# A 4096-cubed matrix product followed by a leaky ReLU

A Trainium2 kernel in Tile, and a series of changes to it. Each change is traced through the code, then its result is given.

The kernel multiplies in fp16 over 1024 by 1024 output regions: the first is accumulated block by block, and the other fifteen each take seven Winograd-type products of half-size blocks, built on VectorE from sums of `a` and `b` blocks. TensorE accumulates into eight PSUM banks, ScalarE and VectorE combine the products into `c` tiles, and the finished tiles are stored from the sync queue. In groups 1 to 3 the seventh product of most regions is itself split into quarter products, with operands in `tq` and `sq`. Operands live in pools with few slots per tag (`x` has three, each `b` tag two, `a16` three), and a new tile waits until the last reader of an older one is done. Squares of the inputs are measured along the way, and the result decides at run time whether a plain bf16 product rewrites `out`.

## The reference

~~~python
import numpy as np
def setup_inputs():
    m, k, n = 4096, 4096, 4096
    return {
        "a": np.random.randn(m, k).astype(np.float32),
        "b": np.random.randn(k, n).astype(np.float32),
        "alpha": np.float32(0.01),
    }
def reference(a: np.ndarray, b: np.ndarray, alpha: np.float32) -> np.ndarray:
    x = np.matmul(a, b)
    return np.where(x > 0, x, alpha * x)
import numpy as _np_drawn
_drawn = setup_inputs
def setup_inputs():
    _np_drawn.random.seed(242238721)
    return _drawn()
~~~

## The kernel

This version passes the check below.

~~~python
from contextlib import ExitStack
import concourse.bass as bass
import concourse.tile as tile
from concourse import mybir
from concourse._compat import with_exitstack
from concourse.masks import make_identity
P = 128
DT = mybir.dt.float16
BF16 = mybir.dt.bfloat16
FP32 = mybir.dt.float32
U32 = mybir.dt.uint32
SQUARE = mybir.ActivationFunctionType.Square
I32 = mybir.dt.int32
ADD = mybir.AluOpType.add
SUB = mybir.AluOpType.subtract
MULT = mybir.AluOpType.mult
MAX = mybir.AluOpType.max
MIN = mybir.AluOpType.min
LE = mybir.AluOpType.is_le
GE = mybir.AluOpType.is_ge
X = mybir.AxisListType.X
XY = mybir.AxisListType.XY
KC = 8
KW = KC * P
KU = 4
RUNS = [2, 1]
NT = 512
MT = 4
RM = MT * P
TURNS = [[0], [0, 1], [1, 2, 3], [2, 3]]
CACHED = 2
EVEN = 4.0
GREATEST = 1e7
LEAST = 1.0
@with_exitstack
def kernel_body(
    ctx: ExitStack,
    tc: tile.TileContext,
    a: bass.AP,
    b: bass.AP,
    alpha,
    out: bass.AP,
):
    nc = tc.nc
    M, K = a.shape
    K2, N = b.shape
    assert K == K2 == KU * KW
    alpha = float(alpha)
    G = M // (2 * RM)
    J = N // (2 * NT)
    small_pool = ctx.enter_context(tc.tile_pool(name="small", bufs=1))
    a_pool = ctx.enter_context(tc.tile_pool(name="ablk", bufs=2))
    x_pool = ctx.enter_context(tc.tile_pool(name="x", bufs=3))
    b_pool = ctx.enter_context(tc.tile_pool(name="bblk", bufs=2))
    a16_pool = ctx.enter_context(tc.tile_pool(name="a16", bufs=3))
    c_pool = ctx.enter_context(tc.tile_pool(name="c", bufs=2))
    dram_pool = ctx.enter_context(tc.tile_pool(name="kept", bufs=1, space=bass.MemoryType.DRAM))
    psum_pool = ctx.enter_context(tc.tile_pool(name="psum", bufs=1, space=bass.MemoryType.PSUM))
    ident = small_pool.tile([P, P], DT, name="ident")
    make_identity(nc, ident)
    ctx.enter_context(tc.manual_schedule())
    w = small_pool.tile([P, NT], DT, name="w")
    nc.vector.memset(w, 0.0)
    x = small_pool.tile([P, 8], FP32, name="x")
    nc.vector.memset(x, 0.0)
    b_two = [x_pool.tile([P, KC // 2, 2 * NT], FP32, name="b_in", tag="x") for _ in range(2)]
    b_in = [b_two[c // 4][:, c % 4, :] for c in range(KC)]
    a_in = x_pool.tile([P, MT, KW], FP32, name="a_in", tag="x")
    per = KC // RUNS[0]
    src = b[:per * P, :2 * NT].rearrange("(p c) n -> p c n", p=P)
    half = per * P // 2
    nc.sync.dma_start(a_in[:, 0, :half], a[:P, :half])
    nc.scalar.dma_start(a_in[:, 0, half:2 * half], a[:P, half:2 * half])
    nc.scalar.dma_start(b_in[0][:, :NT], src[:, 0, :NT])
    nc.sync.dma_start(b_in[0][:, NT:], src[:, 0, NT:])
    nc.scalar.activation(x, x, SQUARE)
    wp = psum_pool.tile([P, NT], FP32, name="wp", tag="ps3")
    for _ in range(11):
        nc.tensor.matmul(wp, w[:, :P], w, start=True, stop=True)
    at = {}
    bt = {}
    def new_a(g, h, u):
        if (g, h, u) not in at:
            tag = f"a{h + 1}{u // 2 + 1}"
            at[g, h, u] = a_pool.tile([P, KC // 2, RM, 2], DT, name=tag, tag=tag)
        return at[g, h, u]
    def new_b(j, u, nt):
        if (j, u, nt) not in bt:
            tag = f"b{u // 2 + 1}{nt + 1}"
            bt[j, u, nt] = b_pool.tile([P, KC, NT], DT, name=tag, tag=tag)
        return bt[j, u, nt]
    def load_a(row, k0, kw, tiles, to, dt=DT):
        kc = kw // P
        held = []
        def fetch():
            a16 = a16_pool.tile([P, 4 * tiles, kw // 4], dt, name="a16")
            for q in range(4):
                src = a[row:row + tiles * P, k0 + q * kw // 4:k0 + (q + 1) * kw // 4]
                nc.gpsimd.dma_start(a16[32 * q:32 * q + 32], src.rearrange("(g i) w -> i g w", i=32))
            held.append(a16)
        def turn(t0=0, t1=tiles):
            parts = to(t0, t1)
            n = kc // 2 // len(parts)
            src = (held[0][:, 4 * t0:4 * t1, :].rearrange("p g w -> p (g w)").bitcast(U32)
                   .rearrange("p (g j c) -> p g c j", j=32, c=kc // 2))
            for i, part in enumerate(parts):
                nc.vector.transpose(
                    part.rearrange("p c m e -> p c (m e)").bitcast(U32)
                    .rearrange("p c (g i) -> p g c i", i=32),
                    src[:, :, i * n:(i + 1) * n, :],
                )
        return fetch, turn
    def pieces_a(g, h, u, urgent=False):
        if u >= 2 or g:
            return [whole_half(g, h, mt, u // 2) for mt in range(MT) if u % 2 == 0]
        tiles = 2 * RUNS[u]
        kw = KW // RUNS[u]
        def piece(mt, tiles, r):
            def to(t0, t1):
                rows = slice((mt + t0) * P, (mt + t1) * P)
                return [new_a(g, h, u)[:, r * kw // P // 2:(r + 1) * kw // P // 2, rows, :]]
            row = ((g * 2 + h) * MT + mt) * P
            return load_a(row, u * KW + r * kw, kw, tiles, to)
        pieces = [piece(mt, tiles, r) for mt in range(0, MT, tiles) for r in range(RUNS[u])]
        if urgent:
            pieces[:1] = [piece(mt, 2, 0) for mt in range(0, MT, 2)]
        return pieces
    def whole_half(g, h, mt, half):
        def to(t0, t1):
            rows = slice((mt + t0) * P, (mt + t1) * P)
            return [new_a(g, h, 2 * half + k)[:, :, rows, :] for k in range(2)]
        return load_a(((g * 2 + h) * MT + mt) * P, half * 2 * KW, 2 * KW, 1, to)
    def rows_of(mat, u, c, wide, whole):
        if u >= 2 or whole:
            per = 2 * KC
            k0 = u // 2 * 2 * KW
            c += u % 2 * KC
        else:
            per = KC // RUNS[u]
            k0 = u * KW + c // per * per * P
        return mat[k0:k0 + per * P, :].rearrange("(p c) n -> p c n", p=P)[:, c % per:c % per + wide, :]
    def b_rows(j, u, c, wide, nt=None, whole=False):
        n0 = j * 2 * NT + (nt or 0) * NT
        return rows_of(b[:, n0:n0 + (2 * NT if nt is None else NT)], u, c, wide, whole)
    def load_b(j, u, c, wide, nt):
        nc.gpsimd.dma_start(new_b(j, u, nt)[:, c:c + wide, :], b_rows(j, u, c, wide, nt))
    def place(g, h, mt, j, nt):
        row = ((g * 2 + h) * MT + mt) * P
        col = (j * 2 + nt) * NT
        return out[row:row + P, col:col + NT]
    def plain(t):
        return t.rearrange("p c m e -> p (c m e)").rearrange("p (c m) -> p c m", c=KC)
    def a_cols(t, c, mt, is_plain=False):
        rows = slice(mt * P, (mt + 1) * P)
        return plain(t)[:, c, rows] if is_plain else t[:, c // 2, rows, c % 2]
    def new_bank(i):
        return psum_pool.tile([P, NT], FP32, name="ps", tag=f"ps{i}")
    stats = small_pool.tile([P, 3, 2, 16], FP32, name="stats")
    nc.gpsimd.memset(stats[:, 0], 0.0)
    nc.gpsimd.memset(stats[:, 1], 3e38)
    nc.gpsimd.memset(stats[:, 2], 0.0)
    class Measure:
        def __init__(self, which, parts, pairs, room=None):
            self.which, self.parts, self.pairs, self.room = which, parts, pairs, room
            self.held = []
        def place(self, n):
            if self.room is not None:
                return self.room[:, n]
            return a16_pool.tile([P, 2048], BF16, name="sq", tag="a16")
        def square(self, n):
            to = self.place(n)
            nc.scalar.activation(to, self.parts[n], SQUARE)
            self.held.append(to)
        def begin(self):
            for n in range(3):
                self.square(n)
        def end(self):
            total, *more = self.held
            nc.vector.tensor_add(total, total, more[0])
            self.square(3)
            nc.vector.tensor_add(total, total, more[1])
            nc.vector.tensor_add(total, total, self.held[3])
            fold(self.which, total, self.place(2), self.pairs)
    def fold(which, total, turned, pairs, weight=1.0):
        n = 1024
        nc.vector.tensor_add(total[:, :n], total[:, :n], total[:, n:2 * n])
        if not pairs:
            n = 512
            nc.vector.tensor_add(total[:, :n], total[:, :n], total[:, n:2 * n])
        nc.vector.transpose(turned[:, :n].bitcast(U32), total[:, :n].bitcast(U32))
        r = small_pool.tile([P, 16], FP32, name="r")
        if pairs:
            nc.vector.tensor_reduce(r, turned[:, :n].rearrange("p (b k) -> p b k", k=64), axis=X, op=ADD)
        else:
            nc.vector.tensor_reduce(
                r.rearrange("p (b e) -> p b e", e=2),
                turned[:, :n].rearrange("p (b k e) -> p b e k", k=32, e=2), axis=X, op=ADD)
        if weight != 1.0:
            nc.vector.tensor_scalar(r, r, weight, None, op0=MULT)
        for n, op in enumerate((MAX, MIN, ADD)):
            nc.vector.tensor_tensor(stats[:, n, which], stats[:, n, which], r, op)
    class MeasureFirst(Measure):
        def end(self):
            for pairs, n in ((False, 0), (True, 2)):
                if n:
                    self.square(3)
                total = self.held[n]
                nc.vector.tensor_add(total, total, self.held[n + 1])
                fold(self.which, total, self.held[n + 1], pairs, 2.0)
    def halves(t):
        t = t.rearrange("p x y -> p (x y)") if len(t.shape) == 3 else t.rearrange("p c m e -> p (c m e)")
        return [t[:, :2048], t[:, 2048:]]
    def mm(ps, h, u, mt, nt, c, first, last):
        nc.tensor.matmul(
            ps, a_cols(at[0, h, u], c, mt, (h, u) == (0, 0)), bt[0, u, nt][:, c, :],
            start=first, stop=last,
        )
    steps = [
        (t // 2, t % 2, u, i == 0, i == len(turn) - 1)
        for t, turn in enumerate(TURNS)
        for i, u in enumerate(turn)
    ]
    fetches = []
    turns = []
    new = []
    seen = {0}
    for i, (_, h, u, _, _) in enumerate(steps):
        made = pieces_a(0, h, u, i == 1) if i else []
        more = []
        if u not in seen:
            more = [lambda u=u, c=c, nt=nt: load_b(0, u, c, 2, nt)
                    for c in range(0, KC, 2) for nt in range(2)]
        seen.add(u)
        new.append(bool(more))
        fetches.append([fetch for fetch, _ in made] + more)
        turns.append([turn for _, turn in made])
    part = {}
    stores = []
    def leaky(t):
        nc.vector.scalar_tensor_tensor(t, t, alpha, t, op0=MULT, op1=MAX if alpha <= 1 else MIN)
    def spill(t, h, mt, banks):
        for nt in range(2):
            kept = part[h][:, mt, nt * NT:(nt + 1) * NT]
            if t == 0:
                if nt:
                    nc.vector.tensor_copy(kept, banks[mt, nt])
                else:
                    nc.scalar.copy(kept, banks[mt, nt])
            else:
                nc.vector.tensor_add(kept, banks[mt, nt], kept)
        if t:
            kept = part[h][:, mt, :]
            leaky(kept)
            row = (h * MT + mt) * P
            if h == 0:
                nc.sync.dma_start(out[row:row + P, :2 * NT], kept)
            else:
                stores.append((out[row:row + P, :2 * NT], kept))
    runs = RUNS[0]
    rw = per * P
    a_rounded = a_pool.tile([P, MT, KW], DT, name="a_rounded", tag="a22")
    order = [("b", 0), ("a", 0, 0, 1), ("a", 1, 0, 1), ("a", 2, 0, 1), ("a", 3, 0, 1)]
    order += [("b", 1), ("b", 2), ("a", 0, 1, 2), ("b", 3), ("a", 2, 1, 1), ("a", 3, 1, 1)]
    order += [("b", c) for c in range(4, KC)]
    for what, i, *more in order:
        if what == "a":
            r, tiles = more
            k = slice(r * rw, (r + 1) * rw)
            src = a[i * P:(i + tiles) * P, k].rearrange("(t p) k -> p t k", p=P)
            if (i, r) != (0, 0):
                nc.sync.dma_start(a_in[:, i:i + tiles, k], src)
        elif i:
            nc.sync.dma_start(b_in[i], b_rows(0, 0, i, 1)[:, 0, :])
    a0 = new_a(0, 0, 0)
    both = []
    def round_a(i, r, tiles):
        k = slice(r * rw, (r + 1) * rw)
        nc.vector.tensor_copy(a_rounded[:, i:i + tiles, k], a_in[:, i:i + tiles, k])
    def turn_a(i, r, tiles):
        k = slice(r * rw, (r + 1) * rw)
        shared = r and tiles == 1
        if shared and i == MT - 1:
            turned = both.pop()
        else:
            tag = "ps7" if r else f"ps{4 + i}"
            turned = psum_pool.tile([P, per, 2 if r else 1, P], DT, name="turned", tag=tag)
        if shared and i < MT - 1:
            both.append(turned)
        cols = a_rounded[:, :, k].rearrange("m t (p c) -> m t c p", c=per)
        for t in range(tiles):
            slot = i - (MT - 2) if shared else t
            for c in range(per):
                nc.tensor.transpose(turned[:, c, slot, :], cols[:, i + t, c, :], ident)
        if both:
            return
        first = MT - 2 if shared else i
        to = plain(a0)[:, r * per:(r + 1) * per, first * P:(i + tiles) * P]
        turned = turned.rearrange("p c t m -> p c (t m)")
        copy = nc.vector.tensor_copy if r else nc.scalar.copy
        copy(to, turned)
    def round_b(i):
        for nt, copy in ((0, nc.scalar.copy), (1, nc.vector.tensor_copy)):
            copy(new_b(0, 0, nt)[:, i, :], b_in[i][:, nt * NT:(nt + 1) * NT])
    there = {"a": [], "b": []}
    waiting = []
    late = []
    banks = {}
    open_bank = {"late": False}
    def mm0(mt, c, nt, stop=False):
        if (mt, nt) == (MT - 1, 1) and not open_bank["late"]:
            late.append(c)
            return
        started = (mt, nt) in banks
        if not started:
            banks[mt, nt] = new_bank(2 * mt + nt)
        mm(banks[mt, nt], 0, 0, mt, nt, c, not started, stop)
    def work(keep=0):
        now = waiting[:len(waiting) - keep]
        del waiting[:len(now)]
        for nt in range(2):
            for mt, c in now:
                mm0(mt, c, nt)
    def ahead(n):
        return next(m for m in range(len(order) - n) if order[n + 1 + m][0] == "b")
    round_a(*order[1][1:])
    for n, (what, i, *more) in enumerate(order):
        if what == "a":
            r, tiles = more
            if n > 1:
                round_a(i, r, tiles)
            turn_a(i, r, tiles)
            work(2 if r and ahead(n) else 0)
            there["a"] += [(i + t, r) for t in range(tiles)]
            waiting += [(i + t, c) for t in range(tiles) for c in there["b"] if c // per == r]
        else:
            round_b(i)
            work()
            there["b"].append(i)
            waiting += [(mt, i) for mt, r in there["a"] if i // per == r]
            if n < len(order) - 1:
                work(2 if ahead(n) else 1)
        if (what, i) == ("b", 3):
            nc.gpsimd.tensor_copy(x[:, :1], new_b(0, 0, 0)[:, 3, :1])
        if (what, i) == ("a", MT - 1) and more[0]:
            open_bank["late"] = True
            for c in late:
                mm0(MT - 1, c, 1)
    room = x_pool.tile([P, 4, KC // 2 * RM], BF16, name="room", tag="x")
    part[0] = x_pool.tile([P, MT, 2 * NT], FP32, name="part", tag="x")
    for fetch in fetches[1]:
        fetch()
    for nt in range(2):
        for mt, c in waiting:
            mm0(mt, c, nt, stop=c == KC - 1)
    turns[1][0](0, 1)
    for mt in range(MT):
        spill(0, 0, mt, banks)
        if mt == 0:
            turns[1][0](1, 2)
    turns[1][1]()
    turns[1][2]()
    for fetch in fetches[2]:
        fetch()
    for i in range(1, len(steps)):
        t, h, u, first, last = steps[i]
        head = 0 if not new[i] else KC // 2 if last else KC
        groups = [([(mt, c) for c in range(head) for mt in range(MT)], None)]
        if i == 1:
            head = KC // RUNS[u]
            groups = [([(mt, c) for mt in range(MT) for c in range(head)], None)]
        groups += [([(mt, c) for c in range(head, KC)], mt if last else None) for mt in range(MT)]
        following = turns[i + 1] if i + 1 < len(steps) else []
        where = [0, 3] if len(following) < 4 else range(4)
        if i > 1 and i + 1 < len(steps):
            for fetch in fetches[i + 1]:
                fetch()
        if i == 5:
            for u, nt in ((u, nt) for u in range(2) for nt in range(2)):
                for c in range(0, KC, 4):
                    load_b(1, u, c, 4, nt)
        t, h, u, first, last = steps[i]
        if first:
            banks = {(mt, nt): new_bank(2 * mt + nt) for mt in range(MT) for nt in range(2)}
            if h not in part:
                part[h] = x_pool.tile([P, MT, 2 * NT], FP32, name="part", tag="x")
        for g, (todo, leaves) in enumerate(groups):
            for mt, c in todo:
                for nt in range(2):
                    mm(banks[mt, nt], h, u, mt, nt, c, first and c == 0, last and c == KC - 1)
            for piece, turn in enumerate(following):
                if where[piece] == g:
                    turn()
            if leaves is not None:
                spill(t, h, leaves, banks)
        if i == 5:
            first_measure = Measure(0, halves(at[0, 1, 0]) + halves(at[0, 1, 1]), True, room)
            first_measure.begin()
        if i == 6:
            first_measure.end()
    kept = dram_pool.tile([2, KU * KW, NT], DT, name="kept")
    regions = [(0, j) for j in range(1, J)]
    regions += [(g, j) for g in range(1, G) for j in ([2, 0, 3, 1] if g == 2 else [2, 0, 1, 3])]
    def fetch_b(i, quads):
        if i >= len(regions):
            return
        for half, nt in quads:
            for u in (2 * half, 2 * half + 1):
                fetch_unit(i, u, nt)
    def fetch_unit(i, u, nt):
        g, j = regions[i]
        half = u // 2
        t = b_pool.tile([P, KC, NT], DT, name="b", tag=f"b{half + 1}{nt + 1}")
        have_b[i, u, nt] = t
        if g and j == CACHED:
            nc.sync.dma_start(t, rows_of(kept[nt], u, 0, KC, True))
        else:
            for c in range(0, KC, 4):
                nc.gpsimd.dma_start(t[:, c:c + 4, :], b_rows(j, u, c, 4, nt, g > 0))
            if j == CACHED:
                wide = KC // (RUNS + [1, 1])[u]
                for c in range(0, KC, wide):
                    nc.sync.dma_start(rows_of(kept[nt], u, c, wide, False), t[:, c:c + wide, :])
    have_b = {(0, u, nt): bt[1, u, nt] for u in range(2) for nt in range(2)}
    s = {}
    whole_s = {}
    first_a = at[0, 0, 0]
    def flat(t):
        if t is first_a:
            return plain(t).rearrange("p (c e) m -> p c m e", e=2)
        return t.rearrange("p c m e -> p (c m e)")
    def like(t, other):
        return t if other is first_a else t.rearrange("p c m e -> p (c m e)")
    def a_sum(to, x0, x1, op):
        if x0 is first_a or x1 is first_a:
            f = lambda t: flat(t) if t is first_a else t
        else:
            f = flat
        nc.vector.tensor_tensor(f(to), f(x0), f(x1), op)
    def new_s(g, name):
        t = whole_s[g, name] = x_pool.tile([P, 2, KC // 2, RM, 2], DT, name=name, tag="x")
        for k in range(2):
            s[g, name, k] = t[:, k]
        return t
    def sum_a(g, name):
        blk = lambda h, half, k: at[g, h, 2 * half + k]
        if name != "s3" and (g, name, 0) not in s:
            new_s(g, name)
        for k in range(2):
            if name == "s1":
                a_sum(s[g, "s1", k], blk(1, 0, k), blk(1, 1, k), ADD)
            elif name == "s2":
                a_sum(s[g, "s2", k], s[g, "s1", k], blk(0, 0, k), SUB)
            elif name == "s3":
                s[g, "s3", k] = blk(1, 0, k)
                a_sum(s[g, "s3", k], blk(0, 0, k), blk(1, 0, k), SUB)
            else:
                a_sum(s[g, "s4", k], blk(0, 1, k), s[g, "s2", k], SUB)
    def operand(g, name, k):
        if name[0] == "s":
            return s[g, name, k]
        return at[g, int(name[1]) - 1, 2 * (int(name[2]) - 1) + k]
    def b_sum(to, x0, x1, op):
        f = lambda t: t.rearrange("p c n -> p (c n)")
        nc.vector.tensor_tensor(f(to), f(x0), f(x1), op)
    def measure(i, which, x, y, room=None):
        if which:
            tiles = [have_b[i, 2 * x + k, y] for k in range(2)]
        else:
            tiles = [at[regions[i][0], x, 2 * y + k] for k in range(2)]
        parts = halves(tiles[0]) + halves(tiles[1])
        if tiles[0] is first_a:
            return MeasureFirst(which, parts, None)
        return Measure(which, parts, not which, room)
    def judge():
        ends = small_pool.tile([P, 3, 2], FP32, name="ends")
        for n, op in enumerate((MAX, MIN, ADD)):
            nc.vector.tensor_reduce(ends[:, n], stats[:, n], axis=X, op=op)
        lines = dram_pool.tile([P, 6], FP32, name="lines")
        nc.sync.dma_start(lines, ends.rearrange("p n w -> p (n w)"))
        line = a16_pool.tile([1, P * 6], FP32, name="line", tag="a16")
        nc.sync.dma_start(line, lines.rearrange("p k -> (p k)").rearrange("(o k) -> o k", o=1))
        by = line.rearrange("o (p n w) -> o n w p", n=3, w=2)
        most, least, total, ok, more = (
            small_pool.tile([1, 2], FP32, name=name) for name in ("most", "least", "total", "ok", "more"))
        for t, n, op in ((most, 0, MAX), (least, 1, MIN), (total, 2, ADD)):
            nc.vector.tensor_reduce(t, by[:, n], axis=X, op=op)
        nc.vector.tensor_scalar(more, least, EVEN, None, op0=MULT)
        nc.vector.tensor_tensor(ok, most, more, LE)
        for t, limit, op in ((most, GREATEST, LE), (least, LEAST, GE), (total, 1e30, LE)):
            nc.vector.tensor_scalar(more, t, limit, None, op0=op)
            nc.vector.tensor_tensor(ok, ok, more, MULT)
        good = small_pool.tile([1, 1], I32, name="good")
        nc.vector.tensor_tensor(good, ok[:, :1], ok[:, 1:], MULT)
        return good
    A11, A12, A22 = (0, 0, 0), (0, 0, 1), (0, 1, 1)
    B11, B12, B21, B22 = ((1, half, nt) for half in range(2) for nt in range(2))
    MEASURED = {
        (0, 1): (None, [A11], B12, B11), (0, 2): (B21, [B22, A22], B12, A12),
        (1, 2): (None, [A11], None, None), (1, 0): (B21, [B22, A12], None, None),
        (1, 1): (B21, [B22, A22], None, None),
        (2, 2): (None, [A11], None, None), (2, 0): (A12, [], None, None),
        (2, 3): (B21, [B22, A22], None, None),
        (3, 2): (None, [A11], None, None), (3, 0): (A12, [A22], None, None),
    }
    EARLY = {(1, 1): B11, (2, 0): B11, (2, 3): B11, (3, 0): B12, (3, 1): B12}
    PRODUCTS = [("a11", 0, 0), ("a12", 1, 0), ("s2", 0, 0), ("s3", 0, 1), ("s1", 0, 0), ("a22", 1, 0), ("s4", 1, 1)]
    HALF = NT // 2
    kept_s = dram_pool.tile([4, P, KC * HALF], DT, name="kept_s")
    kept_s2 = dram_pool.tile([P, 2 * KC * RM], DT, name="kept_s2")
    side = 0
    def quarter_a(t):
        return t.rearrange("p (c m e) -> p c m e", m=HALF, e=2)
    def rooms(i):
        two = x_pool.tile([P, 2, 2, KC * HALF], DT, name="q", tag="x")
        two = [two[:, 0], two[:, 1]]
        three = [a16_pool.tile([P, KC * HALF], DT, name="sq4", tag="a16") for _ in range(3)]
        tq = {2: two[0][:, 0], 1: two[0][:, 1], 4: two[1][:, 0]}
        sq = {1: three[0], 2: three[1], 3: three[2], 4: two[1][:, 1]}
        return tq, sq
    def quarters_b(i):
        return {(k, n): have_b[i, 2 + k, 1][:, :, n * HALF:(n + 1) * HALF] for k in range(2) for n in range(2)}
    def quarters_s4(g):
        return {(h, k): s[g, "s4", k][:, :, h * HALF:(h + 1) * HALF, :] for h in range(2) for k in range(2)}
    def sums_b(i, tq):
        y = quarters_b(i)
        f = lambda n: tq[n].rearrange("p (c n) -> p c n", n=HALF)
        tt = nc.vector.tensor_tensor
        tt(y[0, 1], y[1, 1], y[0, 1], SUB)
        tt(f(2), y[0, 1], y[0, 0], ADD)
        tt(f(1), y[1, 1], f(2), SUB)
        tt(f(4), y[1, 0], f(2), SUB)
    def sums_s4(g, sq):
        x = {key: q.rearrange("p c m e -> p c (m e)") for key, q in quarters_s4(g).items()}
        f = lambda n: sq[n].rearrange("p (c m) -> p c m", m=2 * HALF)
        tt = nc.vector.tensor_tensor
        tt(f(1), x[1, 0], x[1, 1], ADD)
        tt(f(2), f(1), x[0, 0], SUB)
        tt(f(3), x[0, 0], x[1, 0], SUB)
        tt(f(4), x[0, 1], f(2), SUB)
        for n in range(4):
            nc.sync.dma_start(kept_s[n], sq[n + 1])
    def next_a(g, h, half):
        made = [p for k in range(2) for p in pieces_a(g, h, 2 * half + k)]
        return made
    for i, (g, j) in enumerate(regions):
        final = i == len(regions) - 1
        turning = i + 1 < len(regions) and regions[i + 1][0] != g
        B = lambda half, nt, k: have_b[i, 2 * half + k, nt]
        ybank = 0 if i % 2 == 0 else 4
        zbank = 4 - ybank
        def product(n, banks, first):
            name, half, nt = PRODUCTS[n]
            todo = [(k, c) for k in range(2) for c in range(KC)]
            order = [(mt, k, c) for k, c in todo for mt in range(MT)]
            if final and n == 6:
                order = [(mt, k, c) for mt in range(MT) for k, c in todo]
            for mt, k, c in order:
                t = operand(g, name, k)
                nc.tensor.matmul(
                    banks[mt], a_cols(t, c, mt, t is first_a), B(half, nt, k)[:, c, :],
                    start=first and (k, c) == (0, 0), stop=(k, c) == (1, KC - 1), skip_group_check=not first,
                )
        def new_c(side):
            pairs = [c_pool.tile([P, 2, NT], FP32, name="c", tag=f"c{side}") for _ in range(2)]
            return pairs, [pairs[mt // 2][:, mt % 2, :] for mt in range(MT)]
        def keep(banks, side):
            _, kept = new_c(side)
            for mt in range(MT):
                nc.scalar.copy(kept[mt], banks[mt])
            return kept
        def quarters_product(i, y, acc, other, tq, sq):
            pairs, kept = new_c(side)
            block = lambda r, n: pairs[r][:, :, n * HALF:(n + 1) * HALF]
            b = quarters_b(i)
            x = quarters_s4(g)
            f = lambda n: tq[n].rearrange("p (c n) -> p c n", n=HALF)
            into = lambda bank: [bank[:, m * HALF:(m + 1) * HALF] for m in range(2)]
            onto = lambda r, n: [y[2 * r + m][:, n * HALF:(n + 1) * HALF] for m in range(2)]
            pair = lambda bank: bank.rearrange("p (m n) -> p m n", m=2)
            def part(xq, yq, to, first=False):
                for c in range(KC):
                    for m in range(2):
                        rows = slice(m * P, (m + 1) * P)
                        nc.tensor.matmul(
                            to[m], xq[:, c // 2, rows, c % 2], yq[:, c, :],
                            start=first and (c, m) == (0, 0), stop=c == KC - 1, skip_group_check=True,
                        )
            part(x[0, 1], b[1, 0], onto(0, 0))
            part(x[0, 0], b[0, 0], into(acc), True)
            nc.scalar.copy(block(0, 0), pair(acc))
            part(quarter_a(sq[4]), b[1, 1], onto(0, 1))
            part(quarter_a(sq[2]), f(2), into(acc))
            nc.scalar.copy(block(0, 1), pair(acc))
            part(quarter_a(sq[1]), f(1), into(other), True)
            nc.vector.tensor_add(block(0, 1), pair(other), block(0, 1))
            part(quarter_a(sq[3]), b[0, 1], into(acc))
            for n in (1, 0):
                nc.scalar.copy(block(1, n), pair(acc))
            nc.vector.tensor_add(block(1, 1), pair(other), block(1, 1))
            part(x[1, 1], f(4), onto(1, 0))
            for mt in range(MT):
                nc.vector.tensor_add(kept[mt], y[mt], kept[mt])
            return kept
        def add(acc, banks):
            for mt in range(MT):
                nc.vector.tensor_add(acc[mt], banks[mt], acc[mt])
        def leave(acc, h, nt):
            for mt in range(MT):
                leaky(acc[mt])
                nc.sync.dma_start(place(g, h, mt, j, nt), acc[mt])
        if i == 0:
            for u, nt in ((2, 0), (2, 1), (3, 0), (3, 1)):
                fetch_unit(0, u, nt)
            for to, kept_part in stores:
                nc.gpsimd.dma_start(to, kept_part)
            sum_a(g, "s1")
            sum_a(g, "s2")
        coming = {}
        if turning:
            for h in range(2):
                for half in range(2):
                    coming[h, half] = next_a(g + 1, h, half)
        def fetch_a(h, half, some=slice(None)):
            if turning:
                for fetch, turn in coming[h, half][some]:
                    fetch()
                    turn()
        y = [new_bank(ybank + mt) for mt in range(MT)]
        z = [new_bank(zbank + mt) for mt in range(MT)]
        middle, late_ones, fifth, sixth = MEASURED.get((g, j), (None, [], None, None))
        middle = middle and measure(i, *middle)
        late_ones = [measure(i, *x) for x in late_ones]
        first_of_group = i == 0 or regions[i - 1][0] != g
        in_quarters = g > 0 and not turning and not final
        early = measure(i, *EARLY[g, j]) if (g, j) in EARLY else None
        if early:
            early.begin()
        if first_of_group and g:
            nc.sync.dma_start(kept_s2, whole_s[g, "s2"].rearrange("p k c m e -> p (k c m e)"))
        product(0, y, True)
        if early:
            early.end()
        if middle:
            middle.begin()
        u1 = keep(y, side)
        for k in range(2):
            b_sum(B(0, 1, k), B(1, 1, k), B(0, 1, k), SUB)
            b_sum(B(0, 0, k), B(0, 1, k), B(0, 0, k), ADD)
        if middle:
            middle.end()
        fetch_a(0, 0)
        product(1, z, True)
        add(u1, z)
        if first_of_group:
            sum_a(g, "s3")
        leave(u1, 0, 0)
        for k in range(2):
            b_sum(B(1, 0, k), B(1, 0, k), B(0, 0, k), SUB)
        if not g:
            fetch_a(0, 1)
        product(2, y, False)
        if late_ones:
            late_ones[0].begin()
        u2 = keep(y, 1 - side)
        for k in range(2):
            b_sum(B(0, 0, k), B(1, 1, k), B(0, 0, k), SUB)
        if g:
            fetch_a(0, 1)
        if first_of_group:
            sum_a(g, "s4")
        if late_ones:
            late_ones[0].end()
        z = [new_bank(zbank + mt) for mt in range(MT)]
        product(3, z, True)
        v = keep(z, side)
        fetch_b(i + 1, [(0, 1)])
        fetch_a(1, 0)
        for m in late_ones[1:]:
            m.begin()
            m.end()
        if in_quarters:
            tq, sq = rooms(i)
            if first_of_group:
                sums_s4(g, sq)
            else:
                for n in (4, 2, 1, 3):
                    nc.sync.dma_start(sq[n], kept_s[n - 1])
            if len(late_ones) < 2:
                sums_b(i, tq)
        product(4, y, False)
        a21 = None
        if turning:
            new_s(g + 1, "s1")
            t = new_s(g + 1, "s2").rearrange("p k c m e -> p (k c m e)").bitcast(BF16)
            a21 = measure(i + 1, 0, 1, 0, t.rearrange("p (n w) -> p n w", n=4))
            a21.begin()
        add(v, y)
        leave(v, 1, 1)
        if in_quarters and len(late_ones) == 2:
            sums_b(i, tq)
        if a21:
            a21.end()
        if fifth:
            fifth = measure(i + 1, *fifth)
            fifth.begin()
            fifth.end()
        fetch_b(i + 1, [(0, 0)])
        if final:
            good = judge()
        product(5, z, False)
        fetch_b(i + 1, [(1, 0)])
        add(u2, z)
        fetch_a(1, 1, slice(3))
        leave(u2, 1, 0)
        if sixth:
            sixth = measure(i + sixth[0], *sixth)
            sixth.begin()
            sixth.end()
        fetch_a(1, 1, slice(3, None))
        if turning:
            for name in ("s1", "s2"):
                sum_a(g + 1, name)
        if in_quarters:
            kept_c = quarters_product(i, y, new_bank(zbank + 2), new_bank(zbank + 3), tq, sq)
            fetch_b(i + 1, [(1, 1)])
            t = new_s(g, "s2")
            nc.sync.dma_start(t.rearrange("p k c m e -> p (k c m e)"), kept_s2)
            leave(kept_c, 0, 1)
        else:
            product(6, y, False)
            fetch_b(i + 1, [(1, 1)])
            if final:
                even = nc.values_load(good[0:1, 0:1], min_val=0, max_val=1)
            _, kept_c = new_c(side)
            def store(mt):
                nc.sync.dma_start(place(g, 0, mt, j, 1), kept_c[mt])
            for mt in range(MT):
                nc.scalar.copy(kept_c[mt], y[mt])
                leaky(kept_c[mt])
                if not (final and mt == MT - 1):
                    store(mt)
        side = 1 - side
    with tc.If(even == 1) as inputs:
        store(MT - 1)
    with inputs.Else():
        for m in range(M // RM):
            a_blocks = []
            for u in range(KU):
                t = a_pool.tile([P, KC // 2, RM, 2], BF16, name="a", tag=f"a{u // 2 + 1}{m % 2 + 1}")
                for mt in range(0, MT, 2):
                    to = lambda t0, t1: [t[:, :, (mt + t0) * P:(mt + t1) * P, :]]
                    fetch, turn = load_a((m * MT + mt) * P, u * KW, KW, 2, to, BF16)
                    fetch()
                    turn()
                a_blocks.append(t)
            for n in range(N // NT):
                banks = [new_bank(n % 2 * 4 + mt) for mt in range(MT)]
                cols = slice(n * NT, (n + 1) * NT)
                for u in range(KU):
                    t = b_pool.tile([P, KC, NT], BF16, name="b", tag=f"b{u // 2 + 1}{n % 2 + 1}")
                    src = b[u * KW:(u + 1) * KW, cols].rearrange("(p c) n -> p c n", p=P)
                    nc.gpsimd.dma_start(t, src)
                    for c in range(KC):
                        for mt in range(MT):
                            nc.tensor.matmul(
                                banks[mt], a_cols(a_blocks[u], c, mt), t[:, c, :],
                                start=(u, c) == (0, 0), stop=(u, c) == (KU - 1, KC - 1),
                            )
                for mt in range(MT):
                    t = c_pool.tile([P, 2, NT], FP32, name="c", tag=f"c{side}")[:, 0]
                    nc.scalar.copy(t, banks[mt])
                    leaky(t)
                    nc.sync.dma_start(out[(m * MT + mt) * P:(m * MT + mt + 1) * P, cols], t)
_INS = ['a', 'b', 'alpha']
_OUTS = [((4096, 4096), 'float32')]
_NUMBERS = {'alpha': 0.009999999776482582}
def kernel(**inputs):
    import numpy as _np
    import concourse.bacc as _bacc
    import concourse.tile as _tile
    from concourse import mybir as _mybir
    from concourse.bass_utils import run_bass_kernel_spmd as _run
    nc = _bacc.Bacc("TRN2", target_bir_lowering=False, num_devices=1)
    arrays, args = {}, []
    for name in _INS:
        if name in _NUMBERS:
            args.append(_NUMBERS[name])
            continue
        a = _np.ascontiguousarray(inputs[name])
        if a.dtype.kind in "iu":
            a = a.astype(_np.int64)
        arrays[f"in_{name}_dram"] = a
        args.append(nc.dram_tensor(f"in_{name}_dram", a.shape, _mybir.dt.from_np(a.dtype), kind="ExternalInput").ap())
    for i, (shape, dtype) in enumerate(_OUTS):
        dt = _mybir.dt.from_np(_np.dtype(dtype))
        args.append(nc.dram_tensor(f"out_{i}_dram", shape, dt, kind="ExternalOutput").ap())
    with _tile.TileContext(nc) as tc:
        kernel_body(tc, *args)
    r = _run(nc, [arrays], core_ids=[0])
    got = tuple(r.results[0][f"out_{i}_dram"] for i in range(len(_OUTS)))
    return got[0]
~~~

## The check

Each version is built for the chip and then run in the instruction-level simulator with its race detector on. The run must end, and the outputs must be finite and agree with the reference within bounds. A version can fail by a data race (a PSUM bank conflict among them), a semaphore race, a deadlock, NaN or inf, wrong values, a read of memory that it has not written, or a refusal by the build. The simulator fills memory that was never written with NaN and refuses most reads of bytes that still belong to an earlier tile. Tile gives a tile its slot at its first write; tiles of one tag take their slots in the order in which the code first writes them, while other ready work may be reordered; a deadlock over slots is found when the kernel is built.

## Change 1, to the kernel above

~~~diff
--- before.py
+++ after.py
@@ -696,7 +696,9 @@
             a21.begin()
         add(v, y)
         leave(v, 1, 1)
-        if in_quarters and len(late_ones) == 2:
+        if in_quarters and not first_of_group:
+            for n in (4, 2, 1, 3):
+                nc.sync.dma_start(sq[n], kept_s[n - 1])
             sums_b(i, tq)
         if a21:
             a21.end()
@@ -722,9 +724,8 @@
                 sum_a(g + 1, name)
         if in_quarters:
             kept_c = quarters_product(i, y, new_bank(zbank + 2), new_bank(zbank + 3), tq, sq)
-            fetch_b(i + 1, [(1, 1)])
-            t = new_s(g, "s2")
-            nc.sync.dma_start(t.rearrange("p k c m e -> p (k c m e)"), kept_s2)
+            for u, nt in ((3, 1), (1, 1), (2, 1), (0, 1)):
+                fetch_unit(i + 1, u, nt)
             leave(kept_c, 0, 1)
         else:
             product(6, y, False)
~~~

The change drops the reload of `s2` from `kept_s2`, loads `sq` and calls `sums_b` after `leave(v, 1, 1)` in quarter regions that do not open a group, and fetches the next region's units singly. Two things are to be checked: whether `q` can get one of the three `x` slots beside `s1`, `s2` and `s4`, and whether `sums_b` rewrites its `have_b` tiles exactly once per quarter region.

`q` has tag `x`, `bufs=3`. Region (1, 2) writes it first in `tt(f(4), x[0, 1], f(2), SUB)` of `sums_s4`, because `sq[4]` is `two[1][:, 1]`. By then `s1`, `s2` and `s4` of group 1 hold the three slots. Without the reload, `operand(g, "s2", k)` returns the same `s2` in region (1, 0), where `product(2, y, False)` reads it; `s1` and `s4` are read there and later too.

That product needs `b_sum` results made from region (1, 0)'s `b22` units. Both `b22` slots belong to region (1, 2) until `quarters_product` has read them, and `part(quarter_a(sq[4]), b[1, 1], onto(0, 1))` reads `q`. So `q` waits for `s2`, `s2` for region (1, 0), that region for `b22`, and `b22` for `q`.

`sums_b` rewrites `y[0, 1]` in place. Its call under `if len(late_ones) < 2:` stays, so regions (2, 0), (3, 0) and (3, 1) call it twice, and the second call undoes the first subtraction. Those wrong values need a run; the slots already stop the build.

Verdict: it deadlocks.

Result: the version deadlocked.

~~~text
DeadlockException: Deadlock detected!
Tile q_3305 (needed by I-3312, InstTensorTensor from kernel.py::539) is waiting for a slot of tag 'x' of pool 'x' (bufs=3); all of that tag's slots are held by s1_2740, s2_2741, s4_3209.
Tile b_3611 (needed by I-3612, InstDMACopy from kernel.py::418) is waiting for a slot of tag 'b22' of pool 'bblk' (bufs=2); all of that tag's slots are held by b_2950, b_2952.
If the tiles on a line above must be live at the same time, raise bufs= for their tag or give some of them another tag.
  line 798, in kernel: with _tile.TileContext(nc) as tc:
~~~

## Change 2, to the kernel above

This one passes the check and is taken as given; a later change starts from it.

~~~diff
--- before.py
+++ after.py
@@ -181,6 +181,20 @@
             nc.vector.tensor_add(total, total, more[1])
             nc.vector.tensor_add(total, total, self.held[3])
             fold(self.which, total, self.place(2), self.pairs)
+    class MeasureApart(Measure):
+        def load(self):
+            self.loaded = [self.fetch(n) for n in range(3)]
+        def fetch(self, n):
+            to = self.place(n)
+            half, nt, jb = self.parts
+            nc.gpsimd.dma_start(
+                to.bitcast(DT).rearrange("p (c n) -> p c n", n=NT),
+                b_rows(jb, 2 * half + n // 2, n % 2 * 4, 4, nt))
+            return to
+        def square(self, n):
+            to = self.loaded[n] if n < 3 else self.fetch(n)
+            nc.scalar.activation(to, to.bitcast(DT), SQUARE)
+            self.held.append(to)
     def fold(which, total, turned, pairs, weight=1.0):
         n = 1024
         nc.vector.tensor_add(total[:, :n], total[:, :n], total[:, n:2 * n])
~~~

## Change 3, to the kernel above

~~~diff
--- before.py
+++ after.py
@@ -511,8 +511,7 @@
     def quarter_a(t):
         return t.rearrange("p (c m e) -> p c m e", m=HALF, e=2)
     def rooms(i):
-        two = x_pool.tile([P, 2, 2, KC * HALF], DT, name="q", tag="x")
-        two = [two[:, 0], two[:, 1]]
+        two = [b_pool.tile([P, 2, KC * HALF], DT, name="q", tag="b12") for _ in range(2)]
         three = [a16_pool.tile([P, KC * HALF], DT, name="sq4", tag="a16") for _ in range(3)]
         tq = {2: two[0][:, 0], 1: two[0][:, 1], 4: two[1][:, 0]}
         sq = {1: three[0], 2: three[1], 3: three[2], 4: two[1][:, 1]}
@@ -631,15 +630,9 @@
         middle = middle and measure(i, *middle)
         late_ones = [measure(i, *x) for x in late_ones]
         first_of_group = i == 0 or regions[i - 1][0] != g
-        in_quarters = g > 0 and not turning and not final
-        early = measure(i, *EARLY[g, j]) if (g, j) in EARLY else None
-        if early:
-            early.begin()
-        if first_of_group and g:
-            nc.sync.dma_start(kept_s2, whole_s[g, "s2"].rearrange("p k c m e -> p (k c m e)"))
+        next_turning = i + 2 < len(regions) and regions[i + 2][0] != g
+        in_quarters = g > 0 and not turning and not next_turning and not final
         product(0, y, True)
-        if early:
-            early.end()
         if middle:
             middle.begin()
         u1 = keep(y, side)
~~~

The change moves `q` from the `x` tag to two `b12` tiles, narrows `in_quarters`, and removes the `early` measures and the store of `s2` to `kept_s2`. Two things are to be checked: whether `q` can get both `b12` slots after `fetch_b(i + 1, [(0, 1)])` has asked for them, and whether `kept_s2` has been written before `s2` is reloaded from it.

`fetch_b(i + 1, [(0, 1)])` stands before `rooms(i)` and writes two units of the next region with tag `b12`, `bufs=2`. In region (1, 2) they take both slots once `product(3, z, True)` has read the old pair. `q` follows on the same tag; its first write is `tt(f(4), x[0, 1], f(2), SUB)` in `sums_s4`.

The prefetched units are read in region (1, 0), first by `b_sum(B(0, 1, k), B(1, 1, k), B(0, 1, k), SUB)`. There `B(1, 1, k)` has tag `b22`, whose two slots keep region (1, 2)'s units until `quarters_product` has read them. That function multiplies `b[1, 1]`, a half of one of them, with `sq[4]`, which lies in `q`, and reads `b[0, 1]` of the other after that. So `q` waits for the prefetched pair, the pair waits for `b22`, and `b22` waits for `q`; no slot is released.

`kept_s2` still has its reader, `nc.sync.dma_start(t.rearrange("p k c m e -> p (k c m e)"), kept_s2)`, but its only writer is gone. Region (1, 0) would multiply with memory never written. That is a second fault, but the build already ends at the slots.

Verdict: it deadlocks.

Result: the version deadlocked.

~~~text
DeadlockException: Deadlock detected!
Tile q_3305 (needed by I-3312, InstTensorTensor from kernel.py::538) is waiting for a slot of tag 'b12' of pool 'bblk' (bufs=2); all of that tag's slots are held by b_3298, b_3301.
Tile b_3611 (needed by I-3612, InstDMACopy from kernel.py::418) is waiting for a slot of tag 'b22' of pool 'bblk' (bufs=2); all of that tag's slots are held by b_2950, b_2952.
If the tiles on a line above must be live at the same time, raise bufs= for their tag or give some of them another tag.
  line 790, in kernel: with _tile.TileContext(nc) as tc:
~~~

## Change 4, on top of change 2

~~~diff
--- before.py
+++ after.py
@@ -436,7 +436,6 @@
                     nc.sync.dma_start(rows_of(kept[nt], u, c, wide, False), t[:, c:c + wide, :])
     have_b = {(0, u, nt): bt[1, u, nt] for u in range(2) for nt in range(2)}
     s = {}
-    whole_s = {}
     first_a = at[0, 0, 0]
     def flat(t):
         if t is first_a:
@@ -451,7 +450,7 @@
             f = flat
         nc.vector.tensor_tensor(f(to), f(x0), f(x1), op)
     def new_s(g, name):
-        t = whole_s[g, name] = x_pool.tile([P, 2, KC // 2, RM, 2], DT, name=name, tag="x")
+        t = x_pool.tile([P, 2, KC // 2, RM, 2], DT, name=name, tag="x")
         for k in range(2):
             s[g, name, k] = t[:, k]
         return t
@@ -476,7 +475,9 @@
     def b_sum(to, x0, x1, op):
         f = lambda t: t.rearrange("p c n -> p (c n)")
         nc.vector.tensor_tensor(f(to), f(x0), f(x1), op)
-    def measure(i, which, x, y, room=None):
+    def measure(i, which, x, y, jb=None, room=None):
+        if jb is not None:
+            return MeasureApart(which, (x, y, jb), False)
         if which:
             tiles = [have_b[i, 2 * x + k, y] for k in range(2)]
         else:
@@ -515,18 +516,18 @@
         (2, 2): (None, [A11], None, None), (2, 0): (A12, [], None, None),
         (2, 3): (B21, [B22, A22], None, None),
         (3, 2): (None, [A11], None, None), (3, 0): (A12, [A22], None, None),
+        (3, 1): (B12 + (0,), [], None, None), (3, 3): (B12 + (1,), [], None, None),
     }
-    EARLY = {(1, 1): B11, (2, 0): B11, (2, 3): B11, (3, 0): B12, (3, 1): B12}
+    EARLY = [(2, 0), (2, 3), (3, 1)]
     PRODUCTS = [("a11", 0, 0), ("a12", 1, 0), ("s2", 0, 0), ("s3", 0, 1), ("s1", 0, 0), ("a22", 1, 0), ("s4", 1, 1)]
     HALF = NT // 2
+    b_late = False
     kept_s = dram_pool.tile([4, P, KC * HALF], DT, name="kept_s")
-    kept_s2 = dram_pool.tile([P, 2 * KC * RM], DT, name="kept_s2")
     side = 0
     def quarter_a(t):
         return t.rearrange("p (c m e) -> p c m e", m=HALF, e=2)
     def rooms(i):
-        two = x_pool.tile([P, 2, 2, KC * HALF], DT, name="q", tag="x")
-        two = [two[:, 0], two[:, 1]]
+        two = [b_pool.tile([P, 2, KC * HALF], DT, name="q", tag="b12") for _ in range(2)]
         three = [a16_pool.tile([P, KC * HALF], DT, name="sq4", tag="a16") for _ in range(3)]
         tq = {2: two[0][:, 0], 1: two[0][:, 1], 4: two[1][:, 0]}
         sq = {1: three[0], 2: three[1], 3: three[2], 4: two[1][:, 1]}
@@ -564,7 +565,8 @@
         zbank = 4 - ybank
         def product(n, banks, first):
             name, half, nt = PRODUCTS[n]
-            todo = [(k, c) for k in range(2) for c in range(KC)]
+            order_k = ks if name in ("s2", "s1") else (0, 1)
+            todo = [(k, c) for k in order_k for c in range(KC)]
             order = [(mt, k, c) for k, c in todo for mt in range(MT)]
             if final and n == 6:
                 order = [(mt, k, c) for mt in range(MT) for k, c in todo]
@@ -572,7 +574,7 @@
                 t = operand(g, name, k)
                 nc.tensor.matmul(
                     banks[mt], a_cols(t, c, mt, t is first_a), B(half, nt, k)[:, c, :],
-                    start=first and (k, c) == (0, 0), stop=(k, c) == (1, KC - 1), skip_group_check=not first,
+                    start=first and (k, c) == todo[0], stop=(k, c) == todo[-1], skip_group_check=not first,
                 )
         def new_c(side):
             pairs = [c_pool.tile([P, 2, NT], FP32, name="c", tag=f"c{side}") for _ in range(2)]
@@ -646,23 +648,30 @@
         late_ones = [measure(i, *x) for x in late_ones]
         first_of_group = i == 0 or regions[i - 1][0] != g
         in_quarters = g > 0 and not turning and not final
-        early = measure(i, *EARLY[g, j]) if (g, j) in EARLY else None
+        a_later = turning and g > 0
+        middle_apart = isinstance(middle, MeasureApart)
+        early = measure(i, *B11) if (g, j) in EARLY else None
         if early:
             early.begin()
-        if first_of_group and g:
-            nc.sync.dma_start(kept_s2, whole_s[g, "s2"].rearrange("p k c m e -> p (k c m e)"))
+        ks = (1, 0) if b_late else (0, 1)
+        b_late = in_quarters
         product(0, y, True)
         if early:
             early.end()
-        if middle:
+        if middle and not middle_apart:
             middle.begin()
         u1 = keep(y, side)
-        for k in range(2):
+        if middle_apart:
+            middle.load()
+        for k in ks:
             b_sum(B(0, 1, k), B(1, 1, k), B(0, 1, k), SUB)
             b_sum(B(0, 0, k), B(0, 1, k), B(0, 0, k), ADD)
-        if middle:
+        if middle and not middle_apart:
             middle.end()
-        fetch_a(0, 0)
+        if not a_later:
+            fetch_a(0, 0)
+        if middle_apart:
+            middle.begin()
         product(1, z, True)
         add(u1, z)
         if first_of_group:
@@ -670,8 +679,12 @@
         leave(u1, 0, 0)
         for k in range(2):
             b_sum(B(1, 0, k), B(1, 0, k), B(0, 0, k), SUB)
-        if not g:
-            fetch_a(0, 1)
+        if middle_apart:
+            middle.end()
+        apart = late_ones and isinstance(late_ones[0], MeasureApart)
+        if apart:
+            late_ones[0].load()
+        fetch_a(0, 0 if a_later else 1)
         product(2, y, False)
         if late_ones:
             late_ones[0].begin()
@@ -696,21 +709,19 @@
             tq, sq = rooms(i)
             if first_of_group:
                 sums_s4(g, sq)
-            else:
-                for n in (4, 2, 1, 3):
-                    nc.sync.dma_start(sq[n], kept_s[n - 1])
-            if len(late_ones) < 2:
                 sums_b(i, tq)
         product(4, y, False)
         a21 = None
         if turning:
             new_s(g + 1, "s1")
             t = new_s(g + 1, "s2").rearrange("p k c m e -> p (k c m e)").bitcast(BF16)
-            a21 = measure(i + 1, 0, 1, 0, t.rearrange("p (n w) -> p n w", n=4))
+            a21 = measure(i + 1, 0, 1, 0, None, t.rearrange("p (n w) -> p n w", n=4))
             a21.begin()
         add(v, y)
         leave(v, 1, 1)
-        if in_quarters and len(late_ones) == 2:
+        if in_quarters and not first_of_group:
+            for n in (4, 2, 1, 3):
+                nc.sync.dma_start(sq[n], kept_s[n - 1])
             sums_b(i, tq)
         if a21:
             a21.end()
@@ -736,9 +747,8 @@
                 sum_a(g + 1, name)
         if in_quarters:
             kept_c = quarters_product(i, y, new_bank(zbank + 2), new_bank(zbank + 3), tq, sq)
-            fetch_b(i + 1, [(1, 1)])
-            t = new_s(g, "s2")
-            nc.sync.dma_start(t.rearrange("p k c m e -> p (k c m e)"), kept_s2)
+            for u, nt in ((3, 1), (1, 1), (2, 1), (0, 1)):
+                fetch_unit(i + 1, u, nt)
             leave(kept_c, 0, 1)
         else:
             product(6, y, False)
~~~

The change moves `q` to `b12`, keeps `s2` on chip without `kept_s2`, puts `MeasureApart` to use, and reorders loads and the `k` order of two products. Two things are to be checked: whether the `b12` slots pass from the `(0, 1)` prefetch to `q` and on to the refetched units without a cycle, and whether `s1`, `s2` and `s4` can hold all three `x` slots through a group.

In a quarter region `fetch_b(i + 1, [(0, 1)])` writes two `b12` tiles after `product(3, z, True)`, the last reader of the region's own pair. After `quarters_product`, `fetch_unit` is called again for (1, 1) and (0, 1) and replaces both `have_b` entries. The prefetched pair therefore has no reader: its slots are free when its transfers end, and the two `q` tiles take them. `quarters_product` reads `two[0]` last through `f(1)` and `two[1]` last through `f(4)`; then the refetched units enter. Every wait points to earlier work of the same region.

From group 1 on, only `s1`, `s2` and `s4` ask for tag `x`. In the turning region `product(2, y, False)`, `product(4, y, False)` and `product(6, y, False)` read `s2`, `s1` and `s4` for the last time. The next group first writes `s2` in `a21.begin()`, `s1` in `sum_a(g + 1, name)` and `s4` in its first region, so three slots suffice.

`ks` only permutes `k`, in a `b_sum` loop whose two passes touch different tiles and in products that never set `start`. `early.end()` stands before `middle.begin()` and `middle.load()`, so two measures of a region do not need their three `a16` slots at the same time. `sums_b` runs once per quarter region, under `first_of_group` or its negation.

Verdict: it passes the check.

Result: the version passed the check.

## Change 5, on top of change 4

~~~diff
--- before.py
+++ after.py
@@ -513,15 +513,13 @@
         (0, 1): (None, [A11], B12, B11), (0, 2): (B21, [B22, A22], B12, A12),
         (1, 2): (None, [A11], None, None), (1, 0): (B21, [B22, A12], None, None),
         (1, 1): (B21, [B22, A22], None, None),
-        (2, 2): (None, [A11], None, None), (2, 0): (A12, [], None, None),
+        (2, 2): (None, [A11], None, None), (2, 0): (A12, [B11 + (0,)], None, None),
         (2, 3): (B21, [B22, A22], None, None),
         (3, 2): (None, [A11], None, None), (3, 0): (A12, [A22], None, None),
-        (3, 1): (B12 + (0,), [], None, None), (3, 3): (B12 + (1,), [], None, None),
+        (3, 1): (B12 + (0,), [B11 + (1,)], None, None), (3, 3): (B12 + (1,), [B11 + (3,)], None, None),
     }
-    EARLY = [(2, 0), (2, 3), (3, 1)]
     PRODUCTS = [("a11", 0, 0), ("a12", 1, 0), ("s2", 0, 0), ("s3", 0, 1), ("s1", 0, 0), ("a22", 1, 0), ("s4", 1, 1)]
     HALF = NT // 2
-    b_late = False
     kept_s = dram_pool.tile([4, P, KC * HALF], DT, name="kept_s")
     side = 0
     def quarter_a(t):
@@ -565,8 +563,7 @@
         zbank = 4 - ybank
         def product(n, banks, first):
             name, half, nt = PRODUCTS[n]
-            order_k = ks if name in ("s2", "s1") else (0, 1)
-            todo = [(k, c) for k in order_k for c in range(KC)]
+            todo = [(k, c) for k in range(2) for c in range(KC)]
             order = [(mt, k, c) for k, c in todo for mt in range(MT)]
             if final and n == 6:
                 order = [(mt, k, c) for mt in range(MT) for k, c in todo]
@@ -574,7 +571,7 @@
                 t = operand(g, name, k)
                 nc.tensor.matmul(
                     banks[mt], a_cols(t, c, mt, t is first_a), B(half, nt, k)[:, c, :],
-                    start=first and (k, c) == todo[0], stop=(k, c) == todo[-1], skip_group_check=not first,
+                    start=first and (k, c) == (0, 0), stop=(k, c) == (1, KC - 1), skip_group_check=not first,
                 )
         def new_c(side):
             pairs = [c_pool.tile([P, 2, NT], FP32, name="c", tag=f"c{side}") for _ in range(2)]
@@ -650,28 +647,21 @@
         in_quarters = g > 0 and not turning and not final
         a_later = turning and g > 0
         middle_apart = isinstance(middle, MeasureApart)
-        early = measure(i, *B11) if (g, j) in EARLY else None
-        if early:
-            early.begin()
-        ks = (1, 0) if b_late else (0, 1)
-        b_late = in_quarters
+        if middle_apart:
+            middle.load()
         product(0, y, True)
-        if early:
-            early.end()
         if middle and not middle_apart:
             middle.begin()
         u1 = keep(y, side)
         if middle_apart:
-            middle.load()
-        for k in ks:
+            middle.begin()
+        for k in range(2):
             b_sum(B(0, 1, k), B(1, 1, k), B(0, 1, k), SUB)
             b_sum(B(0, 0, k), B(0, 1, k), B(0, 0, k), ADD)
         if middle and not middle_apart:
             middle.end()
         if not a_later:
             fetch_a(0, 0)
-        if middle_apart:
-            middle.begin()
         product(1, z, True)
         add(u1, z)
         if first_of_group:
@@ -691,17 +681,20 @@
         u2 = keep(y, 1 - side)
         for k in range(2):
             b_sum(B(0, 0, k), B(1, 1, k), B(0, 0, k), SUB)
-        if g:
-            fetch_a(0, 1)
         if first_of_group:
             sum_a(g, "s4")
-        if late_ones:
+        if late_ones and not apart:
             late_ones[0].end()
+        if a_later:
+            fetch_a(0, 1)
         z = [new_bank(zbank + mt) for mt in range(MT)]
         product(3, z, True)
         v = keep(z, side)
-        fetch_b(i + 1, [(0, 1)])
+        if not in_quarters:
+            fetch_b(i + 1, [(0, 1)])
         fetch_a(1, 0)
+        if apart:
+            late_ones[0].end()
         for m in late_ones[1:]:
             m.begin()
             m.end()
@@ -747,7 +740,7 @@
                 sum_a(g + 1, name)
         if in_quarters:
             kept_c = quarters_product(i, y, new_bank(zbank + 2), new_bank(zbank + 3), tq, sq)
-            for u, nt in ((3, 1), (1, 1), (2, 1), (0, 1)):
+            for u, nt in ((3, 1), (0, 1), (2, 1), (1, 1)):
                 fetch_unit(i + 1, u, nt)
             leave(kept_c, 0, 1)
         else:
@@ -756,17 +749,12 @@
             if final:
                 even = nc.values_load(good[0:1, 0:1], min_val=0, max_val=1)
             _, kept_c = new_c(side)
-            def store(mt):
-                nc.sync.dma_start(place(g, 0, mt, j, 1), kept_c[mt])
             for mt in range(MT):
                 nc.scalar.copy(kept_c[mt], y[mt])
                 leaky(kept_c[mt])
-                if not (final and mt == MT - 1):
-                    store(mt)
+                nc.sync.dma_start(place(g, 0, mt, j, 1), kept_c[mt])
         side = 1 - side
-    with tc.If(even == 1) as inputs:
-        store(MT - 1)
-    with inputs.Else():
+    with tc.If(even == 0):
         for m in range(M // RM):
             a_blocks = []
             for u in range(KU):
@@ -791,7 +779,7 @@
                                 start=(u, c) == (0, 0), stop=(u, c) == (KU - 1, KC - 1),
                             )
                 for mt in range(MT):
-                    t = c_pool.tile([P, 2, NT], FP32, name="c", tag=f"c{side}")[:, 0]
+                    t = c_pool.tile([P, 2, NT], FP32, name="c", tag=f"c{mt % 2}")[:, 0]
                     nc.scalar.copy(t, banks[mt])
                     leaky(t)
                     nc.sync.dma_start(out[(m * MT + mt) * P:(m * MT + mt + 1) * P, cols], t)
~~~

The change replaces the `early` measures with `MeasureApart` ones, restores the plain `k` order, skips the `(0, 1)` prefetch in quarter regions, and stores every last tile before a lone `tc.If(even == 0)`. Two things are to be checked: whether the `b12` and `b22` slots come free for the new `fetch_unit` order, and whether `out` is complete and correctly ordered whichever way the condition goes.

With `if not in_quarters:` before the prefetch, a quarter region's `b12` order is its own pair, the two `q` tiles, then units (0, 1) and (1, 1). The own pair is last read by `product(3, z, True)`, ahead of `rooms(i)`. `quarters_product` reads `two[0]` last through `f(1)`, `two[1]` through `f(4)`, and both `b22` units through `b[1, 1]` and `b[0, 1]`. For their slots all four `fetch_unit` calls wait for these reads, and none of these reads waits for one of those calls.

A `MeasureApart` holds three `a16` slots; the add of `more[0]` frees one before `square(3)` asks for its tile. `middle.end()` precedes `late_ones[0].load()`, and `late_ones[0].end()` precedes the loads of `sq`.

Every non-quarter region, the final one included, now stores all four `mt`; quarter regions use `leave(kept_c, 0, 1)`. `good` is a product of comparisons, so 0 or 1. At 1 the body is skipped and `out` is complete. At 0 the body writes all 8 by 8 blocks again, and tracked write-after-write dependences put its stores behind the earlier ones.

Verdict: it passes the check.

Result: the version passed the check.

## Change 6, on top of change 4

~~~diff
--- before.py
+++ after.py
@@ -656,11 +656,11 @@
         ks = (1, 0) if b_late else (0, 1)
         b_late = in_quarters
         product(0, y, True)
-        if early:
-            early.end()
         if middle and not middle_apart:
             middle.begin()
         u1 = keep(y, side)
+        if early:
+            early.end()
         if middle_apart:
             middle.load()
         for k in ks:
@@ -689,19 +689,22 @@
         if late_ones:
             late_ones[0].begin()
         u2 = keep(y, 1 - side)
-        for k in range(2):
+        for k in ks:
             b_sum(B(0, 0, k), B(1, 1, k), B(0, 0, k), SUB)
-        if g:
-            fetch_a(0, 1)
         if first_of_group:
             sum_a(g, "s4")
-        if late_ones:
+        if late_ones and not apart:
             late_ones[0].end()
+        if a_later:
+            fetch_a(0, 1)
         z = [new_bank(zbank + mt) for mt in range(MT)]
         product(3, z, True)
         v = keep(z, side)
-        fetch_b(i + 1, [(0, 1)])
+        if not in_quarters:
+            fetch_b(i + 1, [(0, 1)])
         fetch_a(1, 0)
+        if apart:
+            late_ones[0].end()
         for m in late_ones[1:]:
             m.begin()
             m.end()
~~~

The change moves `early.end()` behind `middle.begin()` and `keep`, runs another `b_sum` loop in `ks` order, delays one `fetch_a`, and skips the `(0, 1)` prefetch in quarter regions. Two things are to be checked: whether the three `a16` slots suffice in regions that have both `early` and `middle`, and whether `q` and the next region's units each get their `b12` slots in turn.

`begin` writes three `a16` tiles, and the tag has `bufs=3`. Region (2, 0) has an `early` and, as `middle`, a plain `Measure` of `A12`. `early.begin()` fills the slots, and `middle.begin()` asks for three more before `early.end()` stands in the code.

The adds of `more[0]` and `more[1]` in `early.end()` can run, so two slots pass to `middle`. Its third tile waits, with `early`'s `total` and `middle`'s own two in the slots. `total` stays until `fold`, which needs `early`'s `self.square(3)`, a tile written after `middle`'s third. `middle`'s two stay until `middle.end()`, whose adds follow the blocked add of `self.held[3]`; `tc.manual_schedule()` keeps VectorE's instructions in the order written. The circle is closed. The `b_sum` calls wait there too, so this region's `b11` units are never finished with and `fetch_b(i + 1, [(0, 0)])` gets no slot.

For `b12` the order is sound: `product(3, z, True)` frees the pair for `q`, and `quarters_product` frees `q` for units (1, 1) and (0, 1).

Verdict: it deadlocks.

Result: the version deadlocked.

~~~text
DeadlockException: Deadlock detected!
Tile b_6783 (needed by I-6784, InstDMACopy from kernel.py::432) is waiting for a slot of tag 'b11' of pool 'bblk' (bufs=2); all of that tag's slots are held by b_6115, b_6118.
Tile sq_6431 (needed by I-6432, InstActivation from kernel.py::172) is waiting for a slot of tag 'a16' of pool 'a16' (bufs=3); all of that tag's slots are held by sq_6357, sq_6427, sq_6429.
If the tiles on a line above must be live at the same time, raise bufs= for their tag or give some of them another tag.
  line 824, in kernel: with _tile.TileContext(nc) as tc:
~~~
